# A change to a kernel

A Trainium2 kernel in Tile. Each change is traced through the code before it is run; then its result is given, and at the end why.

## The inputs

From the reference program:

~~~python
D_MODEL = 1024
BATCH = 1
SEQ = 128
DEPTH = 2
DEC_BATCH = 1
DEC_SEQ = 512
PAST_LEN = 256
GRID_W = 64
HEAD_DIM = 64
MIX_WIDTH = D_MODEL
DIFF_WIDTH = MIX_WIDTH // 2
GQA_WIDTH = MIX_WIDTH - DIFF_WIDTH
DIFF_HEADS = DIFF_WIDTH // (2 * HEAD_DIM)
GQA_Q_HEADS = GQA_WIDTH // HEAD_DIM
GQA_KV_HEADS = 2
GQA_REP = GQA_Q_HEADS // GQA_KV_HEADS
DIFF_QK_COLS = 2 * DIFF_HEADS * HEAD_DIM
DIFF_V_COLS = DIFF_HEADS * 2 * HEAD_DIM
GQA_Q_COLS = GQA_Q_HEADS * HEAD_DIM
GQA_KV_COLS = GQA_KV_HEADS * HEAD_DIM
IN_COLS = 2 * DIFF_QK_COLS + DIFF_V_COLS + GQA_Q_COLS + 2 * GQA_KV_COLS
IN_SPLITS = (DIFF_QK_COLS,
             2 * DIFF_QK_COLS,
             2 * DIFF_QK_COLS + DIFF_V_COLS,
             2 * DIFF_QK_COLS + DIFF_V_COLS + GQA_Q_COLS,
             2 * DIFF_QK_COLS + DIFF_V_COLS + GQA_Q_COLS + GQA_KV_COLS)
FFN_HIDDEN = ((8 * D_MODEL + 3 * 256 - 1) // (3 * 256)) * 256
Q_BLOCK = 128
ROPE_THETA = 10000.0
EPS = 1e-6
~~~

The reference program's inputs, by name, type and shape:

~~~text
x_prompt: float32 [1, 128, 1024]
x_sample: float32 [1, 512, 1024]
cache_diff_k: float32 [1, 2, 256, 4, 2, 64]
cache_diff_v: float32 [1, 2, 256, 4, 128]
cache_gqa_k: float32 [1, 2, 256, 2, 64]
cache_gqa_v: float32 [1, 2, 256, 2, 64]
c: float32 [1, 1024]
c_ctx: float32 [1024]
w_mod: float32 [2, 1024, 6144]
b_mod: float32 [2, 6144]
norm_attn: float32 [2, 1024]
w_in: float32 [2, 1024, 2304]
q_norm_a: float32 [2, 64]
k_norm_a: float32 [2, 64]
lambda_q1: float32 [2, 64]
lambda_k1: float32 [2, 64]
lambda_q2: float32 [2, 64]
lambda_k2: float32 [2, 64]
subln: float32 [2, 128]
q_norm_b: float32 [2, 64]
k_norm_b: float32 [2, 64]
w_out: float32 [2, 1024, 1024]
norm_ffn: float32 [2, 1024]
w_gate_up: float32 [2, 1024, 5632]
w_down: float32 [2, 2816, 1024]
~~~

## The kernel

This version passes the check below. Parts that the changes do not touch are left out, as marked.

~~~python
import math
import numpy as np
import concourse.bacc as bacc
import concourse.bass as bass
import concourse.tile as tile
from concourse import mybir
from concourse.bass_utils import run_bass_kernel_spmd
from concourse.masks import make_identity
F32 = mybir.dt.float32
F32R = mybir.dt.float32r
I32 = mybir.dt.int32
AF = mybir.ActivationFunctionType
ALU = mybir.AluOpType
AX = mybir.AxisListType
PSUM = bass.MemoryType.PSUM
P = 128
D = 1024
KC = D // P
DEPTH = 2
SEQ = 128
DEC = 512
NT = SEQ + DEC
NTILE = NT // P
PAST = 256
HID = 2816
# ... lines 26 to 28 left out
HALF = NT // 2
NKEY = DEC + SEQ + PAST
CTX0 = DEC
OLD0 = DEC + SEQ
PARTS = (8, 8, 6)
class Net:
    def __init__(self, nc, tc, ins, outs, pools):
        self.nc, self.tc, self.ins, self.outs = nc, tc, ins, outs
        self.sb, self.ps = pools
    def t(self, shape, tag, dt=F32, bufs=1):
        return self.sb.tile(shape, dt, tag=tag, name=tag, bufs=bufs)
    def S(self):
        return self.ps.tile([P, 1024], F32, tag="S", name="S", bufs=3)
    def mm(self):
        return self.ps.tile([P, 512], F32, tag="mm", name="mm", bufs=2)
    def acc2(self):
        s = self.S()
        return s, s[:, 0:HALF], s[:, 512:512 + HALF]
    def split(self, hi, lo, src, bias=None):
        nc = self.nc
        if bias is None:
            nc.scalar.activation(hi, src, AF.Copy)
            nc.vector.tensor_tensor(lo, src, hi.bitcast(F32), ALU.subtract)
        else:
            nc.scalar.activation(hi, src, AF.Identity, bias=bias)
            nc.vector.scalar_tensor_tensor(lo, src, bias, hi.bitcast(F32), ALU.add, ALU.subtract)
    def rsqrt(self, out, src, scale, n):
# ... lines 56 to 59 left out
        v.tensor_scalar(a, src, scale, EPS, ALU.mult, ALU.add)
        v.tensor_scalar(b.bitcast(I32), a.bitcast(I32), 1, None, ALU.logical_shift_right)
        v.tensor_scalar(c.bitcast(I32), b.bitcast(I32), -1, 0x5F3759DF, ALU.mult, ALU.add)
        for i in range(3):
            v.scalar_tensor_tensor(b, c, -0.5, a, ALU.mult, ALU.mult)
            v.tensor_tensor(b, b, c, ALU.mult)
            v.scalar_tensor_tensor(out if i == 2 else c, b, 1.5, c, ALU.add, ALU.mult)
    def setup(self):
        nc, ins = self.nc, self.ins
        self.ident = self.t([P, P], "ident")
        make_identity(nc, self.ident)
# ... lines 71 to 74 left out
        for l in range(DEPTH):
            r = self.t([P, P], "rows", bufs=2)
            nc.vector.memset(r, 0.0)
            nc.sync.dma_start(r[0:48], ins["b_mod"][l].rearrange("(r c) -> r c", c=P))
            nc.sync.dma_start(r[48:56], ins["norm_attn"][l].rearrange("(r c) -> r c", c=P))
            nc.sync.dma_start(r[56:64], ins["norm_ffn"][l].rearrange("(r c) -> r c", c=P))
            nc.sync.dma_start(r[64:65], ins["subln"][l:l + 1])
            if l == 0:
                nc.sync.dma_start(r[72:80], ins["c"].rearrange("o (r c) -> (o r) c", c=P))
                nc.sync.dma_start(r[80:88], ins["c_ctx"].rearrange("(r c) -> r c", c=P))
            self.rows.append(r)
        self.vec, self.modT = [], []
        for l in range(DEPTH):
            pt = self.mm()
            nc.tensor.transpose(pt[:, 0:P], self.rows[l], self.ident)
            v = self.t([P, 96], "vec", bufs=2)
            nc.vector.tensor_copy(v, pt[:, 0:96])
            self.vec.append(v)
            self.modT.append(self.t([P, 48, 2], "modT", bufs=2))
# ... lines 94 to 97 left out
    def setup_layers(self):
        nc, ins = self.nc, self.ins
        nc.sync.dma_start(self.rope, ins["rope"].rearrange("(t p) d -> p t d", p=P))
        self.gain, self.nlam = [], []
        for l in range(DEPTH):
            g = self.t([P, 4, HD], "gain", bufs=2)
            for i, n in enumerate(("q_norm_a", "k_norm_a", "q_norm_b", "k_norm_b")):
                nc.sync.dma_start(g[:, i], ins[n][l].partition_broadcast(P))
            lv = self.t([P, 4, HD], "P", bufs=3)
            for i, n in enumerate(("lambda_q1", "lambda_q2", "lambda_k1", "lambda_k2")):
                nc.sync.dma_start(lv[:, i], ins[n][l].partition_broadcast(P))
            for i in (0, 2):
                nc.vector.tensor_scalar(g[:, i], g[:, i], HD ** -0.5, None, ALU.mult)
            self.gain.append(g)
            s = self.t([P, 2], "lams", bufs=1)
            nc.vector.tensor_tensor(lv[:, 0:2], lv[:, 0:2], lv[:, 2:4], ALU.mult)
            nc.vector.tensor_reduce(s, lv[:, 0:2], AX.X, ALU.add)
            nc.scalar.activation(s, s, AF.Exp)
            lam = self.t([P, 1], "lam", bufs=2)
            init = 0.8 - 0.6 * math.exp(-0.3 * l)
            nc.vector.scalar_tensor_tensor(lam, s[:, 0:1], init, s[:, 1:2], ALU.add, ALU.subtract)
            self.nlam.append(lam)
            nc.vector.tensor_scalar(self.vec[l][:, 64:65], self.vec[l][:, 64:65], 1.0 - init, None, ALU.mult)
    def load_x(self):
        nc, ins = self.nc, self.ins
        self.xT = [self.t([P, NT], f"x{k}") for k in range(KC)]
        halves = {}
        for h in range(2):
            for t in range(NTILE):
                xt = self.t([P, 512], f"k{h * NTILE + t}")
                src = ins["x_prompt"][0] if t == 0 else ins["x_sample"][0, (t - 1) * P:t * P]
                nc.sync.dma_start(xt, src[:, h * 512:(h + 1) * 512])
                halves[h, t] = xt
        self.stat_begin()
        for k in range(KC):
            ps = self.S()
            for t in range(NTILE):
                nc.tensor.transpose(ps[:, t * P:(t + 1) * P], halves[k // 4, t][:, (k % 4) * P:(k % 4 + 1) * P],
# ... lines 136 to 160 stand in the diff
        m = self.t([P, 512], "P", bufs=3)
        nc.vector.tensor_copy(m, acc)
        pt = self.mm()
        for i in range(4):
            nc.tensor.transpose(pt[:, i * P:(i + 1) * P], m[:, i * P:(i + 1) * P], self.ident)
        for c in range(2):
            src = pt.rearrange("p (i j c) -> p j i c", i=4, j=4)[:, :, :, c]
            dst = self.modT[l][:, 16 * g:16 * g + 16, c].rearrange("p (j i) -> p j i", i=4)
            bias = self.vec[l][:, 16 * g:16 * g + 16].rearrange("p (j i) -> p j i", i=4)
            nc.vector.tensor_tensor(dst, src, bias, ALU.add)
        yield
    def m(self, l, which, k, c):
        return self.modT[l][:, which * KC + k, c:c + 1]
    def stat_begin(self):
        self.ssq = self.t([P, NT], "PT", bufs=2)
    def stat_add(self, k):
# ... lines 177 to 179 left out
        else:
            sq = self.t([P, NT], "P", bufs=3)
            nc.scalar.activation(sq, self.xT[k], AF.Square)
            nc.vector.tensor_tensor(self.ssq, self.ssq, sq, ALU.add)
    def scale_vec(self, l, which):
        nc = self.nc
        a = self.t([P, KC, 2], "A", bufs=2)
        off = 48 if which == 0 else 56
        mo = 8 if which == 0 else 32
        for c in range(2):
            nc.vector.scalar_tensor_tensor(a[:, :, c], self.modT[l][:, mo:mo + KC, c], 1.0,
                                           self.vec[l][:, off:off + KC], ALU.add, ALU.mult)
        return a
    def norm(self, l, which):
        nc = self.nc
        a = self.scale_vec(l, which)
        sh = 0 if which == 0 else 3
        st = self.mm()
        for t in range(NTILE):
            nc.tensor.matmul(st[:, t:t + 1], lhsT=self.ssq[:, t * P:(t + 1) * P], rhs=self.ones, start=True, stop=True)
        r = self.t([P, NTILE], "rstd", bufs=2)
        self.rsqrt(r, st[:, 0:NTILE], 1.0 / D, NTILE)
        rb = self.S()
        for t in range(NTILE):
            nc.tensor.matmul(rb[:, t * P:(t + 1) * P], lhsT=r[:, t:t + 1].broadcast_to([P, P]), rhs=self.ident,
                             start=True, stop=True)
        hi = [self.t([P, NT], f"hi{k}", F32R) for k in range(KC)]
        lo = [self.t([P, NT], f"lo{k}", F32R) for k in range(KC)]
        segs = ((0, P, 1), (P, HALF, 0), (HALF, NT, 0))
        for s, e, c in segs:
            for k in range(KC):
                tmp = self.t([P, NT], "Q", bufs=6)[:, 0:e - s]
                nc.vector.scalar_tensor_tensor(tmp, self.xT[k][:, s:e], a[:, k, c:c + 1], rb[:, s:e],
                                               ALU.mult, ALU.mult)
                self.split(hi[k][:, s:e], lo[k][:, s:e], tmp, bias=self.m(l, sh, k, c))
        return hi, lo
    def wstream(self):
        ins = self.ins
        specs = []
        def rows(w):
            return lambda c0, n: lambda raw: [(raw[:, :, 0:n], w[:, c0:c0 + n].rearrange("(k p) c -> p k c", p=P))]
        for l in range(DEPTH):
            w = ins["w_in"][l]
            for b in self.blocks:
                c0 = b[1]
                key = ("in", l, c0)
                if b[0] == "qb":
                    r0 = b[2]
                    def load(raw, w=w, r0=r0):
                        out = []
                        for r in range(2):
                            for g in range(2):
                                c = 1536 + g * 256 + (r0 + r) * HD
                                out.append((raw[:, :, (2 * r + g) * HD:(2 * r + g + 1) * HD],
                                            w[:, c:c + HD].rearrange("(k p) c -> p k c", p=P)))
                        return out
                else:
                    load = rows(w)(c0, 256)
                for i in range(2):
                    specs.append((key, KC, load, (slice(4 * i, 4 * i + 4), slice(0, 256)), [4, 256]))
            w = ins["w_out"][l]
            for c0 in range(0, D, 256):
                def load(raw, w=w, c0=c0):
                    out = [(raw[:, 0:4, :], w[0:512, c0:c0 + 256].rearrange("(k p) c -> p k c", p=P))]
                    for g in range(2):
                        out.append((raw[g * 64:(g + 1) * 64, 4:8, :],
                                    w[512 + g * 256:512 + (g + 1) * 256, c0:c0 + 256].rearrange("(r p) c -> p r c", p=HD)))
                    return out
                for i in range(2):
                    specs.append((("out", l, c0), KC, load, (slice(0, KC), slice(i * P, (i + 1) * P)), [KC, P]))
            j0 = 0
            for n in PARTS:
                w = ins["w_gate_up"][l]
                for j in range(j0, j0 + n, 2):
                    for i in range(2):
                        for u in range(2):
                            c0 = u * HID + j * P
                            specs.append((("gu", l, c0), KC, rows(w)(c0, 256),
                                          (slice(0, KC), slice(i * P, (i + 1) * P)), [KC, P]))
                w = ins["w_down"][l][j0 * P:(j0 + n) * P]
                for c0 in range(0, D, 256):
                    for i in range(2):
                        specs.append((("dn", l, j0, c0), n, rows(w)(c0, 256),
                                      (slice(0, n), slice(i * P, (i + 1) * P)), [n, P]))
# ... lines 264 to 266 left out
    def w_load(self, upto):
        while self.loaded < min(upto, len(self.specs)):
            key, n, load, sl, shape = self.specs[self.loaded]
            if key not in self.raws:
                raw = self.t([P, 2048], "raw", bufs=2)
                v = raw.rearrange("p (k c) -> p k c", c=256)[:, 0:n]
                for dst, src in load(v):
                    self.nc.sync.dma_start(dst, src)
                self.raws[key] = v
            self.loaded += 1
    def w_prep(self, upto):
        upto = min(upto, len(self.specs))
        while self.prepped < upto:
            i = self.prepped
            self.w_load(i + 1)
            key, n, load, sl, shape = self.specs[i]
            src = self.raws[key][:, sl[0], sl[1]]
            hi = self.t([P, 1024], "whi", F32R, bufs=4).rearrange("p (k c) -> p k c", c=shape[1])[:, 0:shape[0]]
            lo = self.t([P, 1024], "wlo", F32R, bufs=4).rearrange("p (k c) -> p k c", c=shape[1])[:, 0:shape[0]]
            self.split(hi, lo, src)
            self.wt[i] = (hi, lo)
            self.prepped += 1
    def w_next(self, ahead=2):
        i = self.pos
        self.w_prep(i + 1 + ahead)
        self.pos += 1
        return self.wt.pop(i)
    def prod(self, out, pairs):
        n = len(pairs)
        for i, ((lh, ll), (rh, rl)) in enumerate(pairs):
            self.nc.tensor.matmul(out, lhsT=lh, rhs=rh, start=(i == 0), stop=False)
            self.nc.tensor.matmul(out, lhsT=lh, rhs=rl, start=False, stop=False)
# ... lines 299 to 316 stand in the diff
        w = [self.w_next(0 if final else 2), self.w_next(0 if final else 2)]
        dst = []
        if kind in ("qa", "qb"):
            pr0 = arg if kind == "qa" else arg + 4
            dst = [self.t([P, NTILE, P], f"q{pr0 + i}") for i in range(2)]
            self.q.update({pr0 + i: dst[i] for i in range(2)})
        elif kind == "ka":
            dst = [self.t([P, NTILE, P], "Q", bufs=6) for i in range(2)]
        elif kind == "kv":
            dst = [self.t([P, NTILE, P], "Q", bufs=6)]
        nh = 2 * len(dst)
        ss = self.t([P, NTILE * 4], "ss", bufs=2)[:, 0:NTILE * nh] if nh else None
        for t0, nt in ((0, 2), (2, 2), (4, 1)):
            ps = self.S() if nt == 2 else self.mm()
            for i in range(nt):
                tt = (t0 + i) * P
# ... lines 333 to 338 stand in the diff
                continue
            for i, d in enumerate(dst):
                nc.scalar.activation(d[:, t0:t0 + nt, :], pv[:, :, i * P:(i + 1) * P], AF.Copy)
            if kind == "kv":
                nc.scalar.activation(self.V[:, t0:t0 + nt, 512:640], pv[:, :, P:2 * P], AF.Copy)
            sq = self.t([P, 2, 256], "P", bufs=3)[:, 0:nt, 0:nh * HD]
            nc.scalar.activation(sq, pv[:, :, 0:nh * HD], AF.Square)
# ... lines 346 to 356 stand in the diff
                                                      self.V[:, 0, 0:512]))
            return
        nh = 2 * len(dst)
        r = self.t([P, NTILE * 4], "rq", bufs=2)[:, 0:NTILE * nh]
        self.rsqrt(r, ss, 1.0 / HD, NTILE * nh)
        r = r.rearrange("p (t h) -> p t h", t=NTILE)
        gi = {"qa": 0, "ka": 1, "qb": 2, "kv": 3}[kind]
        for i, d in enumerate(dst):
            self.finish_heads(l, d, r[:, :, 2 * i:2 * i + 2], gi)
            pr = arg + i
            if kind == "ka":
                late.append(lambda d=d, pr=pr: nc.sync.dma_start(
                    outs["dk"][0, l, :, pr].rearrange("s c d -> s (c d)"), d[:, 0]))
            elif kind == "kv":
                late.append(lambda d=d: nc.sync.dma_start(outs["gk"][0, l].rearrange("s h d -> s (h d)"), d[:, 0]))
                late.append(lambda: nc.sync.dma_start(outs["gv"][0, l].rearrange("s h d -> s (h d)"),
                                                      self.V[:, 0, 512:640]))
            if kind in ("ka", "kv"):
                self.stack_keys(l, pr, d)
    def finish_heads(self, l, d, r, gi):
        nc = self.nc
        v = d.rearrange("p t (h e) -> p t h e", e=HD)
        nc.vector.tensor_tensor(v, v, r.unsqueeze(3).broadcast_to([P, NTILE, 2, HD]), ALU.mult)
        f = d.rearrange("p t (h e) -> p (t h) e", e=HD)
        nc.gpsimd.tensor_tensor(f, f, self.gain[l][:, gi:gi + 1].broadcast_to([P, 2 * NTILE, HD]), ALU.mult)
        lat = v[:, 1:NTILE]
# ... lines 383 to 385 left out
        for a in range(2):
            s = sin[:, :, a * hh:(a + 1) * hh].unsqueeze(2).broadcast_to([P, 4, 2, hh])
            nc.gpsimd.tensor_tensor(tmp[:, :, :, a * hh:(a + 1) * hh], lat[:, :, :, (1 - a) * hh:(2 - a) * hh], s,
                                    ALU.mult)
        nc.vector.tensor_tensor(lat, lat, cos.unsqueeze(2).broadcast_to([P, 4, 2, HD]), ALU.mult)
        nc.vector.tensor_tensor(lat, lat, tmp, ALU.add)
    def load_cache(self, l):
        nc, ins = self.nc, self.ins
        self.q = {}
        self.V = self.t([P, NTILE + 2, 640], "V")
        self.ks, self.ck = {}, {}
        for pr in range(5):
            ck = self.t([P, 2, P], f"q{pr + 3}")
            old = ins["cache_diff_k"][0, l, :, pr] if pr < 4 else ins["cache_gqa_k"][0, l]
            nc.sync.dma_start(ck, old.rearrange("(t p) a d -> p t (a d)", p=P))
            self.ck[pr] = ck
        nc.sync.dma_start(self.V[:, NTILE:, 0:512], ins["cache_diff_v"][0, l].rearrange("(t p) h d -> p t (h d)", p=P))
        nc.sync.dma_start(self.V[:, NTILE:, 512:640], ins["cache_gqa_v"][0, l].rearrange("(t p) h d -> p t (h d)", p=P))
    def stack_keys(self, l, pr, d):
        nc = self.nc
        ka = self.t([P, NKEY], f"k{2 * pr}", F32R)
        kb = self.t([P, NKEY], f"k{2 * pr + 1}", F32R)
        self.ks[pr] = (ka, kb)
        ck = self.ck[pr]
        ps = self.S()
        tiles = [d[:, t] for t in range(1, NTILE)] + [d[:, 0]] + [ck[:, t] for t in range(2)]
        for i, src in enumerate(tiles):
            nc.tensor.transpose(ps[:, i * P:(i + 1) * P], src, self.ident)
        src = ps[:, 0:NKEY]
        nc.scalar.activation(ka[0:64], src[0:64], AF.Copy)
# ... lines 416 to 530 stand in the diff
        hi, lo = mix
        st = self.S()
        for h in range(4):
            o = self.q[h].rearrange("p t c -> p (t c)")
            sq = self.t([P, NT], "P", bufs=3)
            nc.scalar.activation(sq, o, AF.Square)
            for t in range(NTILE):
                c = h * NTILE + t
                nc.tensor.matmul(st[:, c:c + 1], lhsT=sq[:, t * P:(t + 1) * P], rhs=self.ones, start=True, stop=True)
        r = self.t([P, 4 * NTILE], "rsub", bufs=1)
        self.rsqrt(r, st[:, 0:4 * NTILE], 1.0 / P, 4 * NTILE)
        for h in range(4):
            yield
            o = self.q[h].rearrange("p t c -> p (t c)")
            rb = self.S()
            for t in range(NTILE):
                c = h * NTILE + t
                nc.tensor.matmul(rb[:, t * P:(t + 1) * P], lhsT=r[:, c:c + 1].broadcast_to([P, P]), rhs=self.ident,
# ... lines 549 to 555 stand in the diff
            self.stat_begin()
        for mb in range(KC):
            w = self.w_next()
            s, a0, a1 = self.acc2()
            for out, c in ((a0, 0), (a1, HALF)):
                self.prod(out, [((w[0][:, k], w[1][:, k]), (hi[k][:, c:c + HALF], lo[k][:, c:c + HALF]))
                                for k in range(n)])
            x = self.xT[mb]
            for b, e, c, src in ((0, P, 1, a0[:, 0:P]), (P, HALF, 0, a0[:, P:HALF]), (HALF, NT, 0, a1)):
# ... lines 565 to 571 stand in the diff
            ahi = [None] * n
            alo = [None] * n
            for j in range(n):
                wg = self.w_next()
                g, g0, g1 = self.acc2()
                for out, c in ((g0, 0), (g1, HALF)):
                    self.prod(out, [((wg[0][:, k], wg[1][:, k]), (hi[k][:, c:c + HALF], lo[k][:, c:c + HALF]))
                                    for k in range(KC)])
                sg = self.t([P, 2, HALF], "P", bufs=3)
                nc.scalar.activation(sg, g.rearrange("p (t c) -> p t c", c=512)[:, :, 0:HALF], AF.Silu)
                wu = self.w_next()
                u, u0, u1 = self.acc2()
                for out, c in ((u0, 0), (u1, HALF)):
                    self.prod(out, [((wu[0][:, k], wu[1][:, k]), (hi[k][:, c:c + HALF], lo[k][:, c:c + HALF]))
                                    for k in range(KC)])
                nc.vector.tensor_tensor(sg, u.rearrange("p (t c) -> p t c", c=512)[:, :, 0:HALF], sg, ALU.mult)
# ... lines 588 to 594 stand in the diff
            ps = self.S()
            for t in range(NTILE):
                nc.tensor.transpose(ps[:, t * P:(t + 1) * P], self.xT[k][:, t * P:(t + 1) * P], self.ident)
            o = self.t([P, NTILE, P], "Q", bufs=6)
            src = ps[:, 0:NT].rearrange("p (t c) -> p t c", c=P)
            if k % 2:
                nc.vector.tensor_copy(o, src)
            else:
                nc.scalar.copy(o, src)
            nc.sync.dma_start(self.outs["yp"][0][:, k * P:(k + 1) * P], o[:, 0])
            nc.sync.dma_start(self.outs["ys"][0][:, k * P:(k + 1) * P].rearrange("(t p) c -> p t c", p=P), o[:, 1:])
    def run(self):
# ... lines 607 to 621 stand in the diff
        "subln", "q_norm_b", "k_norm_b", "w_out", "norm_ffn", "w_gate_up", "w_down")
_OUTS = (("yp", (1, SEQ, D)), ("ys", (1, DEC, D)), ("dk", (1, DEPTH, SEQ, 4, 2, HD)), ("dv", (1, DEPTH, SEQ, 4, 2 * HD)),
         ("gk", (1, DEPTH, SEQ, 2, HD)), ("gv", (1, DEPTH, SEQ, 2, HD)))
def rope_table():
    t = np.arange(DEC)
    freqs = np.float32(10000.0) ** (-np.arange(0, HD // 2, 2, dtype=np.float32) / np.float32(HD // 2))
    row = (t // GRID_W).astype(np.float32)[:, None] * freqs
    col = (t % GRID_W).astype(np.float32)[:, None] * freqs
    ang = np.concatenate([row, col], axis=-1).astype(np.float32)
    c, s = np.cos(ang), np.sin(ang)
    return np.ascontiguousarray(np.concatenate([c, c, -s, s], axis=-1).astype(np.float32))
def kernel(**inputs):
    nc = bacc.Bacc("TRN2", target_bir_lowering=False, num_devices=1, dynamic_dma_scratch_size=1024)
    arrays, ins, outs = {}, {}, {}
    for name in _INS + ("rope",):
        a = rope_table() if name == "rope" else np.ascontiguousarray(inputs[name])
        arrays["in_" + name] = a
        ins[name] = nc.dram_tensor("in_" + name, a.shape, mybir.dt.from_np(a.dtype), kind="ExternalInput").ap()
    for name, shape in _OUTS:
        outs[name] = nc.dram_tensor("out_" + name, shape, F32, kind="ExternalOutput").ap()
    with tile.TileContext(nc, schedule_with_timeline_sim=True) as tc:
        with tc.tile_pool(name="sb", bufs=1) as sb, tc.tile_pool(name="ps", bufs=1, space=PSUM) as ps:
            Net(nc, tc, ins, outs, (sb, ps)).run()
    r = run_bass_kernel_spmd(nc, [arrays], core_ids=[0])
    got = r.results[0]
    return tuple(got["out_" + name] for name, _ in _OUTS)
~~~

## The check

Each version is built for the chip and then run in the instruction-level simulator with its race detector on. The run must end, and the outputs must be finite and agree with the reference within bounds. A version can fail by a data race, a semaphore race, a deadlock, NaN or inf, wrong values, a read of memory that it has not written, or a refusal by the build. The simulator fills memory that was never written with NaN and refuses most reads of bytes that still belong to an earlier tile. Tile gives a tile its slot at its first write; tiles of one tag take their slots in the order in which the code first writes them, while other ready work may be reordered; a deadlock over slots is found when the kernel is built. The race detector takes semaphore waits and drains, with what follows from them, as order. Queue order serves between TensorE's matmuls and transposes, except in the row-tile case below; on another engine it does not order a compute instruction's write after an earlier compute instruction's read, whatever the distance. It also counts as data races, when nothing orders them, two engines on one PSUM bank and 32-partition quadrant, reads included; two matmuls from different row tiles of one tiling mode into one bank and quadrant; and two Pool instructions in which different Q7 cores both read or both write the same 16 partitions, the cores being counted from each operand's start partition. A wait on an engine's compute instruction covers its earlier compute instructions. Most reads of SBUF or PSUM bytes last written under another tensor's name are refused, padding included.

## Change 1, to the kernel above

~~~diff
--- before.py
+++ after.py
@@ -136,25 +136,28 @@
                                     self.ident)
             nc.vector.tensor_copy(self.xT[k], ps[:, 0:NT])
             self.stat_add(k)
-    def mod(self, l, g, wide):
-        nc = self.nc
-        w = self.ins["w_mod"]
+    def mod(self, l, g, place):
+        nc = self.nc
         acc = self.mm()
         for k in range(KC):
-            src = w[l, k * P:(k + 1) * P, g * 2048:(g + 1) * 2048]
-            if wide and k % 2:
-                parts = [self.t([P, 1024], tag, bufs=4) for tag in ("whi", "wlo")]
-            else:
-                raw = self.t([P, 2048], "raw", bufs=2)
-                parts = [raw[:, 0:1024], raw[:, 1024:2048]]
-            if wide and k % 2:
-                for i in range(2):
-                    nc.sync.dma_start(parts[i], src[:, i * 1024:(i + 1) * 1024])
-            else:
-                nc.sync.dma_start(raw, src)
+            src = self.ins["w_mod"][l, k * P:(k + 1) * P, g * 2048:(g + 1) * 2048]
+            if place == "Q":
+                dst = [self.t([P, 512], "Q", bufs=6) for _ in range(4)]
+            elif place == "V":
+                if k == g == 0:
+                    self.ring = self.t([P, 2, 2048], "V")
+                dst = [self.ring[:, k % 2]]
+            elif k % 2:
+                dst = [self.t([P, 1024], tag, bufs=4) for tag in ("whi", "wlo")]
+            else:
+                dst = [self.t([P, 2048], "raw", bufs=2)]
+            n = 2048 // len(dst)
+            for i, d in enumerate(dst):
+                nc.sync.dma_start(d, src[:, i * n:(i + 1) * n])
             for j in range(4):
+                c = j * 512
                 nc.tensor.matmul(acc[32 * j:32 * j + 32, :], lhsT=self.cT[:, k, :],
-                                 rhs=parts[j // 2][:, (j % 2) * 512:(j % 2 + 1) * 512],
+                                 rhs=dst[c // n][:, c % n:c % n + 512],
                                  start=(k == 0), stop=(k == KC - 1), tile_position=(0, 32 * j))
             if k < KC - 1:
                 yield
@@ -299,18 +302,19 @@
             self.nc.tensor.matmul(out, lhsT=ll, rhs=rh, start=False, stop=(i == n - 1))
     blocks = (("ka", 512, 0), ("ka", 768, 2), ("kv", 2048, 4), ("va", 1024, 0), ("va", 1280, 256),
               ("qa", 0, 0), ("qa", 256, 2), ("qb", 1536, 0), ("qb", 1792, 2))
-    def project(self, l, h):
+    def project(self, l, h, side):
         self.load_cache(l)
-        post, late = None, []
+        left, self.late = [], []
+        n = len(self.blocks)
         for i, block in enumerate(self.blocks):
-            done = self.project_block(l, h, block, i == len(self.blocks) - 1)
-            if post:
-                self.project_post(l, late, *post)
-            post = done
-        self.project_post(l, late, *post)
-        for f in late:
-            f()
-    def project_block(self, l, h, block, final):
+            if i == n - 1:
+                self.Q = {0: self.stack([self.q[0][:, t] for t in range(1, NTILE)])}
+            done = self.project_block(l, h, block, i == n - 1, side if i > 2 else [])
+            left.append(done)
+            if i and i < n - 1:
+                self.project_post(l, *left.pop(0))
+        return left
+    def project_block(self, l, h, block, final, side):
         nc = self.nc
         hi, lo = h
         kind, c0, arg = block
@@ -333,6 +337,7 @@
                 self.prod(ps[:, i * 512:i * 512 + 256],
                           [((hi[k][:, tt:tt + P], lo[k][:, tt:tt + P]),
                             (w[k // 4][0][:, k % 4], w[k // 4][1][:, k % 4])) for k in range(KC)])
+            self.step(side)
             pv = ps.rearrange("p (t c) -> p t c", c=512)[:, 0:nt]
             if kind == "va":
                 nc.scalar.activation(self.V[:, t0:t0 + nt, arg:arg + 256], pv[:, :, 0:256], AF.Copy)
@@ -346,11 +351,22 @@
             nc.vector.tensor_reduce(ss.rearrange("p (t h) -> p t h", t=NTILE)[:, t0:t0 + nt],
                                     sq.rearrange("p t (h d) -> p t h d", d=HD), AX.X, ALU.add)
         return kind, arg, dst, ss
-    def project_post(self, l, late, kind, arg, dst, ss):
+    def flush(self):
+        for f in self.late:
+            f()
+        self.late.clear()
+    @staticmethod
+    def step(side):
+        while side:
+            try:
+                next(side[0])
+                return
+            except StopIteration:
+                side.pop(0)
+    def project_post(self, l, kind, arg, dst, ss):
         nc, outs = self.nc, self.outs
-        for f in late:
-            f()
-        late.clear()
+        self.flush()
+        late = self.late
         if kind == "va":
             if arg:
                 late.append(lambda: nc.sync.dma_start(outs["dv"][0, l].rearrange("s h d -> s (h d)"),
@@ -416,115 +432,175 @@
         nc.scalar.activation(kb[64:128], src[64:128], AF.Copy)
         nc.vector.tensor_tensor(ka[64:128], src[0:64], ka[0:64].bitcast(F32), ALU.subtract)
         nc.vector.tensor_tensor(kb[0:64], src[64:128], kb[64:128].bitcast(F32), ALU.subtract)
-    def scores(self, Q, j, ks, t):
-        nc = self.nc
-        Qd, Ql = Q[j], Q[2]
+    def stack(self, tiles):
+        nc = self.nc
+        ps = self.mm()
+        for i, src in enumerate(tiles):
+            nc.tensor.transpose(ps[:, i * P:(i + 1) * P], src, self.ident)
+        Q = [self.t([P, 512], "Q", F32R, bufs=6) for _ in range(3)]
+        for j in range(2):
+            own, other = slice(64 * j, 64 * j + 64), slice(64 - 64 * j, 128 - 64 * j)
+            nc.scalar.activation(Q[j][own], ps[own], AF.Copy)
+            nc.vector.tensor_tensor(Q[2][own], ps[own], Q[j][own].bitcast(F32), ALU.subtract)
+            nc.sync.dma_start(Q[j][other].bitcast(F32), Q[j][own].bitcast(F32))
+        return Q
+    def dots(self, out, Q, j, cols, keys, k0):
+        nc = self.nc
+        n = out.shape[1]
+        own = slice(64 * j, 64 * j + 64)
+        nc.tensor.matmul(out, lhsT=Q[j][:, cols], rhs=keys[:, k0:k0 + n], start=True, stop=False)
+        nc.tensor.matmul(out, lhsT=Q[2][own, cols], rhs=keys[own, k0:k0 + n], start=False, stop=True)
+    def scores(self, pr, t):
+        nc = self.nc
+        n = DEC + PAST
+        out = []
+        for j in range(2):
+            s = self.S()
+            keys = self.ks[min(pr, 4)][j]
+            cols = slice((t - 1) * P, t * P)
+            self.dots(s[:, 0:DEC], self.Q[pr], j, cols, keys, 0)
+            self.dots(s[:, DEC:n], self.Q[pr], j, cols, keys, OLD0)
+            mx = self.t([P, 1], "mx", bufs=8)
+            nc.vector.tensor_reduce(mx, s[:, 0:n], AX.X, ALU.max, negate=True)
+            p = (self.t([P, 1024], "whi", bufs=4) if j == 0 else self.t([P, n], "P", bufs=3))[:, 0:n]
+            den = self.t([P, 1], "den", bufs=8)
+            nc.scalar.activation(p, s[:, 0:n], AF.Exp, bias=mx, accum_out=den)
+            r = self.t([P, 1], "rden", bufs=8)
+            nc.vector.reciprocal(r, den)
+            out.append((p, r))
+        return out
+    def scores_ctx(self, Q, pairs):
+        nc = self.nc
         s = self.S()
-        n = P if t == 0 else DEC + PAST
-        cols = slice(t * P, (t + 1) * P)
-        regs = ((0, P, CTX0),) if t == 0 else ((0, DEC, 0), (DEC, DEC + PAST, OLD0))
-        kk = ks[j]
-        for a, b, k0 in regs:
-            nc.tensor.matmul(s[:, a:b], lhsT=Qd[:, cols], rhs=kk[:, k0:k0 + b - a], start=True, stop=False)
-            nc.tensor.matmul(s[:, a:b], lhsT=Ql[64 * j:64 * j + 64, cols], rhs=kk[64 * j:64 * j + 64, k0:k0 + b - a],
-                             start=False, stop=True)
-        mx = self.t([P, 1], "mx", bufs=8)
-        nc.vector.tensor_reduce(mx, s[:, 0:n], AX.X, ALU.max, negate=True)
-        p = self.t([P, 1024], "whi", bufs=4)[:, 0:n] if j == 0 else self.t([P, 768], "P", bufs=3)[:, 0:n]
-        den = self.t([P, 1], "den", bufs=8)
-        nc.scalar.activation(p, s[:, 0:n], AF.Exp, bias=mx, accum_out=den)
-        r = self.t([P, 1], "rden", bufs=8)
+        sv = s.rearrange("p (h c) -> p h c", c=P)
+        for i, pr in enumerate(pairs):
+            for j in range(2):
+                self.dots(sv[:, 4 * j + i], Q, j, slice(i * P, (i + 1) * P), self.ks[min(pr, 4)][j], CTX0)
+        mx = self.t([P, 8], "mxc", bufs=1)
+        nc.vector.tensor_reduce(mx, sv, AX.X, ALU.max, negate=True)
+        p = self.t([P, 8, P], "whi", bufs=4)
+        den = self.t([P, 8], "denc", bufs=1)
+        for i in range(8):
+            nc.scalar.activation(p[:, i], sv[:, i], AF.Exp, bias=mx[:, i:i + 1], accum_out=den[:, i:i + 1])
+        r = self.t([P, 8], "rdenc", bufs=1)
         nc.vector.reciprocal(r, den)
         return p, r
-    def stack_queries(self, pr):
-        nc = self.nc
-        ps = self.S()
-        for t in range(NTILE):
-            nc.tensor.transpose(ps[:, t * P:(t + 1) * P], self.q[pr][:, t], self.ident)
-        Q = [self.t([P, NT], "Q", F32R, bufs=6) for _ in range(3)]
-        src = ps[:, 0:NT]
-        for j in range(2):
-            half = src[64 * j:64 * j + 64]
-            nc.scalar.activation(Q[j][64 * j:64 * j + 64], half, AF.Copy)
-            nc.sync.dma_start(Q[j][64 - 64 * j:128 - 64 * j].bitcast(F32), Q[j][64 * j:64 * j + 64].bitcast(F32))
-            nc.vector.tensor_tensor(Q[2][64 * j:64 * j + 64], half, Q[j][64 * j:64 * j + 64].bitcast(F32), ALU.subtract)
-        return Q
-    def weights(self, l, isA, num):
+    def combine(self, l, p0, r0, p1, r1):
+        self.nc.gpsimd.tensor_scalar(p1, p1, r1, self.nlam[l], ALU.mult, ALU.mult)
+        self.nc.vector.scalar_tensor_tensor(p0, p0, r0, p1, ALU.mult, ALU.subtract)
+    def mix_values(self, l, pr, t, num, mix):
         nc = self.nc
         (p0, r0), (p1, r1) = num
+        isA = pr < 4
         if isA:
-            nc.gpsimd.tensor_scalar(p1, p1, r1, self.nlam[l], ALU.mult, ALU.mult)
-            nc.vector.scalar_tensor_tensor(p0, p0, r0, p1, ALU.mult, ALU.subtract)
-            return [p0]
-        nc.gpsimd.tensor_scalar(p0, p0, r0, 1.0, ALU.mult, ALU.mult)
-        nc.gpsimd.tensor_scalar(p1, p1, r1, 1.0, ALU.mult, ALU.mult)
-        return [p0, p1]
-    def mix_values(self, l, pr, t, num, mix):
-        nc = self.nc
-        isA = pr < 4
-        vi = [0] if t == 0 else list(range(1, NTILE + 2))
-        n = len(vi) * P
+            self.combine(l, p0, r0, p1, r1)
+            ws = [p0]
+        else:
+            nc.gpsimd.tensor_scalar(p0, p0, r0, 1.0, ALU.mult, ALU.mult)
+            nc.gpsimd.tensor_scalar(p1, p1, r1, 1.0, ALU.mult, ALU.mult)
+            ws = [p0, p1]
         pts = []
-        for j, p in enumerate(self.weights(l, isA, num)):
-            if t or not j:
-                ps = self.S()
-            c0 = 0 if t else j * P
-            for i in range(len(vi)):
-                nc.tensor.transpose(ps[:, c0 + i * P:c0 + (i + 1) * P], p[:, i * P:(i + 1) * P], self.ident)
-            pt = self.t([P, 1024], "wlo", bufs=4)[:, 0:n]
+        nk = NTILE + 1
+        for j, p in enumerate(ws):
+            ps = self.S()
+            for i in range(nk):
+                nc.tensor.transpose(ps[:, i * P:(i + 1) * P], p[:, i * P:(i + 1) * P], self.ident)
+            pt = self.t([P, 1024], "wlo", bufs=4)[:, 0:nk * P]
             if j:
-                nc.vector.tensor_copy(pt, ps[:, c0:c0 + n])
-            else:
-                nc.scalar.activation(pt, ps[:, c0:c0 + n], AF.Copy)
+                nc.vector.tensor_copy(pt, ps[:, 0:nk * P])
+            else:
+                nc.scalar.activation(pt, ps[:, 0:nk * P], AF.Copy)
             pts.append(pt)
         if t == 1:
             self.o = self.mm()
-        o = self.o[:, (t - 1) * P:t * P] if t else ps[:, 512:512 + P]
-        for i, v in enumerate(vi):
-            first, last = i == 0, i == len(vi) - 1
+        o = self.o[:, (t - 1) * P:t * P]
+        for i in range(nk):
+            first, last = i == 0, i == nk - 1
             if isA:
-                nc.tensor.matmul(o, lhsT=self.V[:, v, pr * P:(pr + 1) * P], rhs=pts[0][:, i * P:(i + 1) * P],
+                nc.tensor.matmul(o, lhsT=self.V[:, i + 1, pr * P:(pr + 1) * P], rhs=pts[0][:, i * P:(i + 1) * P],
                                  start=first, stop=last)
             else:
                 for j in range(2):
-                    nc.tensor.matmul(o[64 * j:64 * j + 64], lhsT=self.V[:, v, 512 + 64 * j:576 + 64 * j],
+                    nc.tensor.matmul(o[64 * j:64 * j + 64], lhsT=self.V[:, i + 1, 512 + 64 * j:576 + 64 * j],
                                      rhs=pts[j][:, i * P:(i + 1) * P], start=first, stop=last,
                                      tile_position=(0, 64 * j))
-        if t in (0, 4):
-            cols = slice(P, NT) if t else slice(0, P)
-            src = self.o if t else o
+        if t == 4:
             if isA:
-                nc.vector.tensor_copy(self.q[pr].rearrange("p t c -> p (t c)")[:, cols], src)
-            else:
-                self.split(mix[0][pr][:, cols], mix[1][pr][:, cols], src)
-    def attention(self, l):
+                nc.vector.tensor_copy(self.q[pr].rearrange("p t c -> p (t c)")[:, P:NT], self.o)
+            else:
+                self.split(mix[0][pr][:, P:NT], mix[1][pr][:, P:NT], self.o)
+    def mix_ctx(self, l, pairs, num, mix):
+        nc = self.nc
+        p, r = num
+        isA = pairs[0] < 4
+        if isA:
+            for i in range(4):
+                a, b = i, 4 + i
+                self.combine(l, p[:, a], r[:, a:a + 1], p[:, b], r[:, b:b + 1])
+            ws = [p[:, i] for i in range(4)]
+        else:
+            nc.gpsimd.tensor_tensor(p, p, r.unsqueeze(2).broadcast_to([P, 8, P]), ALU.mult)
+            ws = [p[:, i] for i in range(8)]
+        ps = self.S()
+        for i, w in enumerate(ws):
+            nc.tensor.transpose(ps[:, i * P:(i + 1) * P], w, self.ident)
+        pt = self.t([P, 8, P], "wlo", bufs=4)
+        n = len(ws)
+        nc.scalar.activation(pt[:, 0:n], ps[:, 0:n * P].rearrange("p (h c) -> p h c", c=P), AF.Copy)
+        o = self.S()
+        for i, pr in enumerate(pairs):
+            oc = o[:, i * P:(i + 1) * P]
+            if isA:
+                nc.tensor.matmul(oc, lhsT=self.V[:, 0, pr * P:(pr + 1) * P], rhs=pt[:, i], start=True, stop=True)
+            else:
+                for j in range(2):
+                    nc.tensor.matmul(oc[64 * j:64 * j + 64], lhsT=self.V[:, 0, 512 + 64 * j:576 + 64 * j],
+                                     rhs=pt[:, 4 * j + i], start=True, stop=True, tile_position=(0, 64 * j))
+        for i, pr in enumerate(pairs):
+            oc = o[:, i * P:(i + 1) * P]
+            if isA:
+                nc.vector.tensor_copy(self.q[pr][:, 0], oc)
+            else:
+                self.split(mix[0][pr][:, 0:P], mix[1][pr][:, 0:P], oc)
+    def attention(self, l, left):
         mix = ([self.t([P, NT], f"hi{k}", F32R) for k in range(KC)],
                [self.t([P, NT], f"lo{k}", F32R) for k in range(KC)])
-        units = [(pr, t) for pr in range(8) for t in (1, 2, 3, 4, 0)]
-        side = [self.mod(l, 1, False), self.mod(l, 2, False)]
-        if l + 1 < DEPTH:
-            side.append(self.mod(l + 1, 0, False))
+        groups = [0, "A", 1, 2, 3, 4, "B", 5, 6, 7]
+        members = {"A": (0, 1, 2, 3), "B": (4, 5, 6, 7)}
+        units = []
+        for g in groups:
+            units += [(g, 0)] if g in members else [(g, t) for t in (1, 2, 3, 4)]
         norm = self.subln(l, mix)
-        Q = {0: self.stack_queries(0)}
         queue = []
-        for u, (pr, t) in enumerate(units):
-            ks = self.ks[pr if pr < 4 else 4]
-            queue.append((pr, t, [self.scores(Q[pr], j, ks, t) for j in range(2)]))
-            if t == 2 and pr < 7:
-                Q[pr + 1] = self.stack_queries(pr + 1)
+        def finish():
+            g, t, num = queue.pop(0)
+            if g in members:
+                self.mix_ctx(l, members[g], num, mix)
+            else:
+                self.mix_values(l, g, t, num, mix)
+        for u, (g, t) in enumerate(units):
+            if g in members:
+                queue.append((g, t, self.scores_ctx(self.Q.pop(g), members[g])))
+            else:
+                queue.append((g, t, self.scores(g, t)))
+            if t in (0, 2):
+                i = groups.index(g) + 1
+                if i < len(groups):
+                    n = groups[i]
+                    self.Q[n] = self.stack([self.q[pr][:, 0] for pr in members[n]] if n in members else
+                                           [self.q[n][:, t] for t in range(1, NTILE)])
+            if left and u % 2:
+                self.project_post(l, *left.pop(0))
             if len(queue) > 2:
-                a, b, num = queue.pop(0)
-                self.mix_values(l, a, b, num, mix)
-            if u >= 22:
+                finish()
+            if u == 5:
+                self.flush()
+            if u >= 20:
                 next(norm, None)
-            while side:
-                if next(side[0], self) is not self:
-                    break
-                side.pop(0)
-            if not side and u > 32:
+            if u > 28:
                 self.w_load(self.pos + 4)
-        for a, b, num in queue:
-            self.mix_values(l, a, b, num, mix)
+        while queue:
+            finish()
         return mix
     def subln(self, l, mix):
         nc = self.nc
@@ -549,7 +625,7 @@
                                  start=True, stop=True)
             nc.vector.scalar_tensor_tensor(o, o, self.vec[l][:, 64:65], rb[:, 0:NT], ALU.mult, ALU.mult)
             self.split(hi[h], lo[h], o)
-    def residual(self, l, act, which, n, last):
+    def residual(self, l, act, which, n, last, side=()):
         nc = self.nc
         hi, lo = act
         if last:
@@ -565,7 +641,8 @@
                 nc.vector.scalar_tensor_tensor(x[:, b:e], src, self.m(l, which, mb, c), x[:, b:e], ALU.mult, ALU.add)
             if last:
                 self.stat_add(mb)
-    def ffn(self, l, h):
+            self.step(side)
+    def ffn(self, l, h, side):
         nc = self.nc
         hi, lo = h
         for pi, n in enumerate(PARTS):
@@ -588,7 +665,8 @@
                 ahi[j] = self.t([P, NT], f"k{j}", F32R)
                 alo[j] = self.t([P, NT], f"q{j}", F32R)
                 self.split(ahi[j], alo[j], sg.rearrange("p t c -> p (t c)"))
-            self.residual(l, (ahi, alo), 5, n, pi == len(PARTS) - 1 and l < DEPTH - 1)
+                self.step(side)
+            self.residual(l, (ahi, alo), 5, n, pi == len(PARTS) - 1 and l < DEPTH - 1, side)
     def store(self):
         nc = self.nc
         for k in range(KC):
@@ -607,15 +685,19 @@
         self.wstream()
         self.setup()
         self.load_x()
-        for _ in self.mod(0, 0, True):
+        for _ in self.mod(0, 0, "start"):
             pass
         self.setup_layers()
         for l in range(DEPTH):
             self.w_prep(self.pos + 2)
-            self.project(l, self.norm(l, 0))
-            mix = self.attention(l)
+            side = [] if l else [self.mod(l, 1, "Q"), self.mod(l, 2, "Q")]
+            left = self.project(l, self.norm(l, 0), side)
+            mix = self.attention(l, left)
             self.residual(l, mix, 2, KC, True)
-            self.ffn(l, self.norm(l, 1))
+            side = [self.mod(l + 1, g, "V") for g in range(3)] if l + 1 < DEPTH else []
+            self.ffn(l, self.norm(l, 1), side)
+            while side:
+                self.step(side)
         self.store()
 _INS = ("x_prompt", "x_sample", "cache_diff_k", "cache_diff_v", "cache_gqa_k", "cache_gqa_v", "c", "c_ctx", "w_mod",
         "b_mod", "norm_attn", "w_in", "q_norm_a", "k_norm_a", "lambda_q1", "lambda_k1", "lambda_q2", "lambda_k2",
~~~

### Trace

1. The hunks in order.
- `mod`: `place` selects the staging of `w_mod` rows: four [P,512] tiles of tag "Q" (bufs=6), a ring [P,2,2048] of tag "V", or raw/whi/wlo. `acc` stays one "mm" tile, held across yields.
- `project`: takes `side`, builds `self.Q[0]` before the last block, returns unposted blocks in `left`.
- `project_block`: `self.step(side)` after each of three `prod` groups.
- `flush`, `step`, `project_post`: late DMAs move to `self.late`.
- `stack`, `dots`, `scores`, `scores_ctx`: query stacks are three [P,512] "Q" tiles built through "mm"; context scores of four pairs share one "S" tile; new tags mxc, denc, rdenc.
- `combine`, `mix_values`, `mix_ctx`: latent and context mixing separated.
- `attention`: 34 units in ten groups, leftover posts, `norm` stepped from u=20.
- `residual`, `ffn`: step `side`.
- `run`: layer 0's mod groups 1 and 2 run inside `project`; layer 1's three run inside layer 0's `ffn`.

2. How many side steps does `project` give? `side if i > 2 else []` covers blocks 3 to 8, three steps each: 18. The step stands before the `continue` of "va". Each `mod` has seven yields in the k loop and a final one: 8 steps. When a generator ends, `step` pops it and advances the next in the same call. Steps 1 to 8 run group 1, steps 9 to 16 group 2, and steps 17 and 18 (block 8) find nothing. `modT[0]` is complete before `residual` and `norm(l, 1)` read it. In `ffn`, 22 + 24 steps cover the 24 needed.

3. Do the "Q" slots suffice in `project`, layer 0? Allocations: ka0 two tiles, ka1 two, `stack_keys` reads them in the post, and their `dk` DMAs wait in `late`. ka0 is posted after block 1 and flushed after block 2. ka1 is posted after block 2 and flushed after block 3. The kv tile is posted after block 3 and its `gk` DMA is flushed after block 4. The line filling `tmp` in `finish_heads` is left out, so its tag is not known.
During block 3 the ka1 pair and the kv tile are live: 3 of 6 slots. The first step wants four tiles, each read by one matmul (n=512, `dst[c // n]`). Tile 0 is loaded, matmul j=0 reads it, and it is released without needing tile 3. The fourth tile takes a slot freed by an earlier one, since slots come from a free pool. The mod tiles stream through even one free slot. In block 8 the three `self.Q[0]` tiles are live and mod allocates nothing. No cycle follows.

4. "mm" (bufs=2) in `project`. Group 1's `acc` is live from block 3, step 1, to block 5, step 2; the (4,1) group uses the other slot and frees it after its copies. At step 8 `m` copies `acc`, then `pt = self.mm()` needs a slot while the current `ps` is an "S" tile. Step 9 falls in block 5's (4,1) group: `ps` holds one slot, the new `acc` the other, since `pt` is released by the adds of step 8. Before block 8, `stack` takes the second slot next to `acc`, and its readers need three "Q" slots that the mod tiles of step 15 release after their matmuls. Step 16 ends the group. At most two are held at once.

5. The "V" ring. `self.ring` is made once at `k == g == 0`, after layer 0's V has had its last readers (`mix_ctx` for B, `mix_values` for 7, the `dv`/`gv` DMAs flushed in `project`). Each half is fully written by its DMA before the four matmuls, and the trip k+2 write is ordered behind those reads by Tile. Size is 16384 bytes against V's 7×640×4 = 17920: no growth. `load_cache(1)` takes the slot after step 24. The "mm" tag has no other user in the printed `ffn`; `acc` and `pt` fill two.

6. Posting order. Block 0 is appended without a post; i=1 to 7 post blocks 0 to 6; `left` returns blocks 7 and 8 (qb, pairs 4,5 and 6,7). `self.Q[0]` reads `q[0]`, posted with block 5 at i=6. In `attention` the posts run at u=1 and u=3. Stack A (u=1) needs `q[0..3]`, posted by i=7. Stack 4 is built at u=14 and stack B at u=18, after both posts. Tag "ss" has bufs=2: block 6's is consumed at i=7, so blocks 7 and 8 hold the two slots. The q-tag reuse of `ck` is unchanged: `stack_keys` for pairs 0 to 4 is done by block 3.

7. Stack lifetimes, "Q" = 6. u=0..3 use Q[0], A is built at u=1, 1 at u=4 after Q[0]'s last read at u=3, 2 at u=6 after A's read at u=4. Two stacks live: 6 slots. If the unseen `tmp` were tagged "Q", the post at u=1 would find all six held; it could wait for Q[0], read until u=3, which needs a "P" slot freed by `finish()` at u=2, independent of the post. Tag-order first writes hold, as the next "Q" tile comes at u=4. The deciding line is not printed.

8. "mm" in `attention`. `self.o` is allocated in `mix_values` at t=1, two units late: group 0 at u=2, freed at u=5. `stack` at u=4 takes the other slot. One `o` and one `stack` tile at most.

9. "whi" and "P". The queue holds three units: three "whi" and three "P". The `w_next(0 if final else 2)` of the last block leaves no prepared weights in "whi". From u=20, `subln` needs a "P" tile `sq`; it is called after `finish()`, with two units queued, leaving one slot. Fine at every u.

10. Does `subln` read finished values? Units: group 3 is u=13..16, finished at u=18; A finished at u=6. The first `next(norm)` at u=20 follows. Steps u=21..24 do the four heads. Does `mix_ctx` A overwrite `q[pr][:, 0]` early? Stack A read those at u=1, and later stacks read only tiles 1 to 4.

11. PSUM row tiles in `scores_ctx`. `sv[:, 4*j + i]`: j=0 lands in columns 0..511 (bank 0), j=1 in 512..1023 (bank 1). The 64-row matmul for j=0 uses rows 0..63, for j=1 rows 64..127, so different row tiles write different banks. Within a bank each `dots` group opens and closes before the next `start=True`, so cleared bits hurt no open sum. Across tiles Tile's release orders reuse. `mix_ctx` uses column tiles on disjoint partitions, which the Trainium skill's "PSUM — Partial Sum Buffer" allows.

12. Index agreement. `p[:, i]` and `p[:, 4+i]` are the two halves of pair i, matching `combine` and `pt[:, 4*j + i]`. `V[:, i + 1]`, i=0..5, gives tiles 1..4 (latent) and 5, 6 (cache), matching key columns 0..511 and OLD0. All four tiles of `stack`'s `ps` are written, so [P,512] reads are covered. All eight accumulator columns of `den` are written before `reciprocal`. The Pool operands all start at partition 0 in SBUF. `mix_ctx` for A copies only `pt[:, 0:4]` and reads only those.

13. Legality and space. The stack's subtract has one PSUM and one SBUF input on the same partitions. New tags add three small tiles; "Q" keeps its [P,640] size.

14. Weighing. No printed line yields a fault. The riskiest new access is the pair of 64-row matmuls into one "S" tile, closed by `sv[:, 4 * j + i]`. The remaining risk is a slot deadlock on "Q" or "P" through the unseen `tmp`. The forecast is a pass.

Verdict before the run: it passes the check (chance of passing: 66 in 100).

### Result

The version passed the check.

## Why change 1 passed

A near version failed with a data race:

~~~text
PsumBankConflict: PSUM bank conflict (core 0): PE WRITE(S_2466) and the earlier PE WRITE(S_2466) both use PSUM bank 4, partitions 0-31, and nothing orders them: the earlier instruction is PE instruction #1339 and engine PE is only synchronized with PE instructions through #1323. PSUM collision: two Tensor Engine matmuls from different row tiles (stationary operands at SBUF partitions 0 and 64, tiling mode 64x128) write the same PSUM bank quadrant (partitions 0-127 and 0-127) without ordering. The PE array runs different row tiles of one tiling mode concurrently; on trn2 this is NRT error 1004 (PSUM_COLLISION) at 4 or more fp32 columns per matmul and silently wrong sums at 1-2 columns.
[cut]
~~~

From that version to this one:

~~~diff
--- before.py
+++ after.py
@@ -476,5 +476,5 @@
         for i, pr in enumerate(pairs):
             for j in range(2):
-                self.dots(sv[:, 2 * i + j], Q, j, slice(i * P, (i + 1) * P), self.ks[min(pr, 4)][j], CTX0)
+                self.dots(sv[:, 4 * j + i], Q, j, slice(i * P, (i + 1) * P), self.ks[min(pr, 4)][j], CTX0)
         mx = self.t([P, 8], "mxc", bufs=1)
         nc.vector.tensor_reduce(mx, sv, AX.X, ALU.max, negate=True)
@@ -536,7 +536,7 @@
         if isA:
             for i in range(4):
-                a, b = 2 * i, 2 * i + 1
+                a, b = i, 4 + i
                 self.combine(l, p[:, a], r[:, a:a + 1], p[:, b], r[:, b:b + 1])
-            ws = [p[:, 2 * i] for i in range(4)]
+            ws = [p[:, i] for i in range(4)]
         else:
             nc.gpsimd.tensor_tensor(p, p, r.unsqueeze(2).broadcast_to([P, 8, P]), ALU.mult)
@@ -556,5 +556,5 @@
                 for j in range(2):
                     nc.tensor.matmul(oc[64 * j:64 * j + 64], lhsT=self.V[:, 0, 512 + 64 * j:576 + 64 * j],
-                                     rhs=pt[:, 2 * i + j], start=True, stop=True, tile_position=(0, 64 * j))
+                                     rhs=pt[:, 4 * j + i], start=True, stop=True, tile_position=(0, 64 * j))
         for i, pr in enumerate(pairs):
             oc = o[:, i * P:(i + 1) * P]
~~~

The riskiest new code is `scores_ctx`, which puts eight score blocks into one [P,1024] fp32 "S" tile, two banks of 512 columns. Each `dots` call ends with a 64-row matmul, `lhsT=Q[2][own, cols]`: partitions 0..63 for j=0, 64..127 for j=1. These are two row tiles of one tiling mode.

The rule comes from the check and the message: matmuls from different row tiles of one tiling mode may not write one bank and quadrant unordered, and queue order does not serve. The Trainium skill's "PSUM — Partial Sum Buffer" agrees: error 1004 from four fp32 columns up. Here each matmul writes 128.

`sv[:, 4 * j + i]` keeps it right: j=0 fills blocks 0..3 (columns 0..511), j=1 fills blocks 4..7 (columns 512..1023), one bank per row tile.

The near version wrote `sv[:, 2 * i + j]`. For i=0 this sends j=0 to columns 0..127 and j=1 to 128..255 of the same bank. The message fits: two PE writes to S_2466, bank 4, stationary operands at partitions 0 and 64, mode 64x128. The pair is likely these two matmuls. `dots` is the same in both versions; in `scores`, `s = self.S()` inside the j loop gives each row tile its own tile. `a, b = i, 4 + i` and `pt[:, 4 * j + i]` follow the new layout. A chip run: not run.

The trace in hindsight. Step 11 decided it, placing j=0 and j=1 of `sv[:, 4 * j + i]` in different banks, the conflict that the near version met.

Step 9 is false in "The queue holds three units: three "whi" and three "P"": a context unit (A, B) takes one "whi" tile and no "P" tile, so a queue of three units that contains A or B holds two "P". Three is the maximum, and the step's conclusion stands.

Step 3 is false in "In block 8 the three `self.Q[0]` tiles are live and mod allocates nothing": step 16 is block 8's first step and runs k=7 of group 2, which writes four "Q" tiles. Three slots stay free beside `self.Q[0]`, and each mod tile is released after one matmul, so the step's conclusion stands.

Step 10 is false in "later stacks read only tiles 1 to 4": stack B, built at u=18, reads tile 0 of pairs 4 to 7. `mix_ctx` for A writes tile 0 of pairs 0 to 3 only, so its conclusion stands.

Steps 3 and 7 rested on the left-out line that allocates `tmp`; step 5 rested on the printed part of `ffn`. The result settles the slot-deadlock doubt on "Q" and "P": the build found no cycle.

To carry over. When several 64-row matmuls with stationary operands at partitions 0 and 64 are packed into one multi-bank PSUM tile, convert each output index to columns and check that the two row tiles fall in different 512-column fp32 banks. Then check that every later reader uses the same index.
